# A change to a kernel

A Trainium2 kernel in Tile. Each change is traced through the code before it is run; then its result is given, and at the end why.

## The inputs

From the reference program:

~~~python
D_MODEL = 1024
BATCH = 1
SEQ = 1024
DEPTH = 1
CHUNK = 64
D_SHORT = D_MODEL
D_CONF = D_MODEL
SHORT_K = 3
CONF_K = 31
D_FF = -(-8 * D_MODEL // (3 * 256)) * 256
N_MOD = 6
EPS = 1e-6
LN_EPS = 1e-5
SPLITS = (D_SHORT, 2 * D_SHORT, 3 * D_SHORT,
          3 * D_SHORT + D_CONF, 3 * D_SHORT + 2 * D_CONF,
          3 * D_SHORT + 2 * D_CONF + D_MODEL)
D_IN = 3 * D_SHORT + 2 * D_CONF + 2 * D_MODEL
kernel_name = 'hybrid_shortconv_conformer_gated_block'
_drawn_inputs = setup_inputs
def setup_inputs(seed: int = 0) -> dict:
    key = jax.random.key(seed)
    ks = jax.random.split(key, 20)
    n = jax.random.normal
    d = D_MODEL
    return {
        'x': n(ks[0], (BATCH, SEQ, d), jnp.float32),
        'c': n(ks[1], (BATCH, d), jnp.float32),
        'w_ada': n(ks[2], (DEPTH, d, N_MOD * d), jnp.float32) * (0.5 * d ** -0.5),
        'b_ada': n(ks[3], (DEPTH, N_MOD * d), jnp.float32) * 0.02,
        'norm_mix_g': 1.0 + 0.05 * n(ks[4], (DEPTH, d), jnp.float32),
        'w_in': n(ks[5], (DEPTH, d, D_IN), jnp.float32) * d ** -0.5,
        'conv_short_w': n(ks[6], (DEPTH, SHORT_K, D_SHORT), jnp.float32) * SHORT_K ** -0.5,
        'w_short_out': n(ks[7], (DEPTH, D_SHORT, d), jnp.float32) * D_SHORT ** -0.5,
        'conv_conf_w': n(ks[8], (DEPTH, CONF_K, D_CONF), jnp.float32) * CONF_K ** -0.5,
        'conv_conf_b': n(ks[9], (DEPTH, D_CONF), jnp.float32) * 0.02,
        'conf_ln_g': 1.0 + 0.05 * n(ks[10], (DEPTH, D_CONF), jnp.float32),
        'conf_ln_b': n(ks[11], (DEPTH, D_CONF), jnp.float32) * 0.02,
        'w_conf_out': n(ks[12], (DEPTH, D_CONF, d), jnp.float32) * D_CONF ** -0.5,
        'w_o': n(ks[13], (DEPTH, d, d), jnp.float32) * d ** -0.5,
        'norm_ffn_g': 1.0 + 0.05 * n(ks[14], (DEPTH, d), jnp.float32),
        'w_ffn_in': n(ks[15], (DEPTH, d, 2 * D_FF), jnp.float32) * d ** -0.5,
        'w_ffn_out': n(ks[16], (DEPTH, D_FF, d), jnp.float32) * D_FF ** -0.5,
        'final_norm_g': 1.0 + 0.05 * n(ks[17], (d,), jnp.float32),
    }
def setup_inputs(seed=0):
    import zlib
    import numpy as np
    out = dict(_drawn_inputs(seed))
    spreads = {}
    factors = {'norm_mix_g': 3.012,
     'conv_conf_b': 25.169,
     'conf_ln_g': 46.514,
     'conf_ln_b': 64.0,
     'norm_ffn_g': 4.231}
    for name, (base, spread) in spreads.items():
        noise = np.random.default_rng([zlib.crc32(name.encode()), seed]).standard_normal(out[name].shape)
        drawn = base * np.exp(spread * noise) if base else spread * noise
        out[name] = __import__('jax').numpy.asarray(drawn.astype(out[name].dtype))
    for name, factor in factors.items():
        out[name] = (out[name] * factor).astype(out[name].dtype)
    return out
~~~

## The kernel

This version passes the check below. Parts that the changes do not touch are left out, as marked.

~~~python
from contextlib import ExitStack, contextmanager
import numpy as np
import concourse.bass as bass
import concourse.tile as tile
from concourse import mybir
from concourse._compat import with_exitstack
F32 = mybir.dt.float32
F32R = mybir.dt.float32r
AF = mybir.ActivationFunctionType
ALU = mybir.AluOpType
P = 128
D = 1024
T = 1024
H = 512
KC = D // P
DFF = 2816
FC = DFF // P
SK = 3
CK = 31
EPS = 1e-6
LN_EPS = 1e-5
V_GMIX, V_GFFN, V_GFIN, V_LNG, V_LNB, V_CB = (8 * i for i in range(6))
V_SW = 48
V_CW = V_SW + SK * KC
V_ADA = V_CW + CK * KC
NV = V_ADA + 48
ADA_ORDER = [b for k in range(KC) for b in (8 + k, k)] + list(range(16, 48))
LEAD = 7
GATES = 3
BEGUN = 2
WHOLE = 3
CLOCK = (10, 3, (5,), 9, 4)
KEPT = 3
SECOND = [*range(KC - KEPT, KC), *range(KC - KEPT)]
SQ_PARTS = (4, 2, 2)
X1_AT = 5
SUM_AT = (X1_AT + 1, 1)
AHEAD = 2
S2_AT = (2, 3, 4)
PAIRS = [
# ... lines 41 to 45 left out
CONV_FROM, CONV_DUALS = 1.0, 11.2
NORM_AT = (1, 2)
RSTD_AT = 3
LAG = 2
APART = 3
POOL_LAST = (1, 4, 7)
PRODUCTS = "1265734"
GROUPS = 3, 4, 4
FIRST = [sum(GROUPS[:g]) for g in range(len(GROUPS))]
PIECES = [(0, 512), (512, 256), (768, 256)]
LAST_PRODUCTS = "12674"
FILL = 248
@with_exitstack
def block_kernel(ctx: ExitStack, tc: tile.TileContext, x0, xT, c, vecs, ada, w_first, w_plain, w_duals,
                 w_short, w_conf, w_o, w_fi, w_fo0, w_fo1, outT):
    nc = tc.nc
    def pool(name, bufs, **kw):
        return ctx.enter_context(tc.tile_pool(name=name, bufs=bufs, **kw))
    def open_pool(name, bufs, stack=None, **kw):
        p = tc.tile_pool(name=name, bufs=bufs, reuse_waits="tile", **kw)
        return p, (stack.enter_context(p) if stack else p.__enter__())
    def close(*pools):
        for p, _ in reversed(pools):
            p.__exit__(None, None, None)
# ... lines 70 to 82 left out
    def ps_tile(name):
        return psp.tile([P, H], F32, tag="ps", name=name)
    def ps2_tile(name):
        return ps2p.tile([P, H], F32, tag="ps2", name=name)
    def hl_tile(name, dt=F32R):
        return tp.tile([P, H], dt, tag="t", name=name)
    def s_tile(name, dt=F32):
        return hl_tile(name, dt)
    def g_tile(name):
        return gsp.tile([P, H], F32, tag="gs", name=name)
    def f32(t):
        return t.bitcast(F32)
    halves = (slice(0, H), slice(H, T))
    nc.gpsimd.memset(fill.tile([P, FILL], F32, name="fill"), 0.0)
    vec = cp.tile([P, NV], F32, name="vec")
    cs = cp.tile([P, D], F32, name="cs")
    ones = cp.tile([P, P], F32, name="ones")
    nc.vector.memset(ones, 1.0)
    eps1 = cp.tile([P, 1], F32, name="eps1")
    nc.vector.memset(eps1, EPS)
    eps2 = cp.tile([P, 1], F32, name="eps2")
    nc.vector.memset(eps2, LN_EPS)
    mod = cp.tile([P, 48], F32, name="mod")
    naff1 = cp.tile([P, KC], F32, name="naff1")
    aff2 = cp.tile([P, KC], F32, name="aff2")
    ng = cp.tile([P, V_LNG], F32, name="ng")
    wsum = cp.tile([P, CK // 2 * KC], F32, name="wsum")
    def col(base, k):
        return vec[:, base + k : base + k + 1]
    def modc(i):
        return mod[:, i : i + 1]
    raws = [rawp] * 3 + [rawbp] * 2
    def raw_tile(n=1024, home=None):
        if home is None:
            raws.append(raws.pop(0))
        return (home or raws[-1]).tile([P, 1024], F32, tag="raw", name="raw")[:, :n]
    def load(src, n=1024, home=None):
        raw = raw_tile(n, home)
        with tc.issue_after(x1_load[0]) if x1_load else ExitStack():
            load.ins = nc.sync.dma_start(raw, src).ins
        return raw
    x1_load = []
    pool_los = []
    def weights(src, n=1024, after=(), lo_engine=nc.vector):
        return split_w(load(src, n), n, after, lo_engine)
    def split_w(raw, n, after=(), lo_engine=nc.vector):
        wh = whp.tile([P, 1024], F32R, tag="wh", name="wh")[:, :n]
        wl = wlp.tile([P, 1024], F32R, tag="wl", name="wl")[:, :n]
        with ExitStack() as order:
            for ins in after:
                order.enter_context(tc.issue_after(ins))
            hi = nc.scalar.copy(wh, raw)
            lo = lo_engine.tensor_tensor(wl, raw, f32(wh), ALU.subtract)
        split_w.hi, split_w.lo = hi.ins, lo.ins
        if n == T and lo_engine is nc.gpsimd:
            pool_los.append((hi.ins, lo.ins))
        return wh, wl
    def dual_units(mats, n, early=0, eng=nc.vector):
        a = {}
        def get(*blocks):
            for b in blocks:
                a[b] = load(mats[("11", "12", "21", "22").index(b)], n)
        def sums(which, after=None):
            if "1" in which:
                a["s1"] = a["22"] if early == 2 else raw_tile(n)
                eng.tensor_tensor(a["s1"], a["21"], a["22"], ALU.add)
            with tc.issue_after(after) if after else ExitStack():
                if "3" in which:
                    eng.tensor_tensor(a["21"], a["21"], a["11"], ALU.add)
                if "2" in which:
                    dual_units.ins = eng.tensor_tensor(a["11"], a["11"], a["s1"], ALU.add).ins
        def begin():
            with tc.issue_after(load.ins):
                get("21", "22")
            yield
            eng.tensor_tensor(a["22"], a["21"], a["22"], ALU.add)
            with tc.issue_after(load.ins):
                get("11")
            yield
            a["s2"] = s2p.tile([P, T], F32, tag="x1", name="s2")[:, :n]
            with tc.issue_after(mix.half_0):
                eng.tensor_tensor(a["s2"], a["11"], a["22"], ALU.add)
            yield
        def unit_begun(m):
            get(*{"1": ("11",), "2": ("12",), "5": ("21", "22"), "7": ("11", "12"), "4": ("22",)}.get(m, ()))
            if m == "5":
                sums("1")
            elif m == "7":
                sums("3")
                eng.tensor_tensor(a["12"], a["12"], a["s2"], ALU.add)
            return split_w(a[{"1": "11", "2": "12", "6": "s2", "5": "s1", "7": "21", "3": "12", "4": "22"}[m]], n, (), eng)
        def unit(m, after=None):
            if "s2" in a:
                return unit_begun(m)
            if early == 2:
                get(*{"1": ("11",), "2": ("12",), "6": ("21", "22", "11"), "3": ("12",), "4": ("22",)}.get(m, ()))
            elif early:
                get(*{"1": ("11",), "2": ("12", "21", "22", "11")}.get(m, ()))
            elif m == "1":
                get("11", "12", "21", "22")
            if m in "12":
                w = split_w(a["1" + m], n, (), eng)
                if eng is nc.gpsimd:
                    sums("13" if m == "1" else "2")
                return w
            if m == "6" and eng is not nc.gpsimd:
                sums("132", after)
            if m == "3":
                eng.tensor_tensor(a["12"], a["12"], a["11"], ALU.add)
            return split_w(a[{"6": "11", "5": "s1", "7": "21", "3": "12", "4": "22"}[m]], n, (), eng)
        return {m: (lambda *after, m=m: unit(m, *after)) for m in PRODUCTS} | {"begin": begin()}
    def apart_units(mats, eng, on_eng=PRODUCTS, after=None):
        a = {}
        def add(out, x, y):
            unit.eng.tensor_tensor(out, x, y, ALU.add)
            return out
        def get(b):
            return load(mats[("11", "12", "21", "22").index(b)])
        def unit(m):
            unit.eng = eng if m in on_eng else nc.gpsimd
            if m in "12":
                raw = get("1" + m)
            elif m == "6":
                for b in ("21", "22", "11"):
                    a[b] = get(b)
                with tc.issue_after(after()) if after else ExitStack():
                    a["s1"] = add(a["22"], a["21"], a["22"])
                    if "6" in on_eng:
                        raw = a["s2"] = add(raw_tile(), a["11"], a["s1"])
                    else:
                        a["s3"] = add(a["21"], a["21"], a["11"])
                        raw = a["s2"] = add(a["11"], a["11"], a["s1"])
            elif m == "7":
                raw = a["s3"] if "s3" in a else add(a["21"], a["21"], a["11"])
            elif m == "3":
                raw = get("12")
                add(raw, raw, a["s2"])
            else:
                raw = a["s1"] if m == "5" else get("22")
            return split_w(raw, 1024, (), unit.eng)
        return {m: (lambda m=m: unit(m)) for m in PRODUCTS}
    def added_units(mats):
        a = {}
        mat = dict(zip(("11", "12", "21", "22"), mats))
        def add(raw, b):
            nc.gpsimd.dma_start(raw, mat[b], accum_op=ALU.add)
            return raw
        def unit(m):
            if m == "6":
                a["s1"] = add(load(mat["22"]), "21")
                raw = a["s2"] = load(mat["11"])
                nc.vector.tensor_tensor(raw, raw, a["s1"], ALU.add)
            elif m == "7":
                raw = add(load(mat["21"]), "11")
            elif m == "3":
                raw = add(a["s2"], "12")
            else:
                raw = a["s1"] if m == "5" else load(mat[{"1": "11", "2": "12", "4": "22"}[m]])
            return split_w(raw, 1024)
        return {m: (lambda m=m: unit(m)) for m in PRODUCTS}
    plan = [None] * KC
    plan += [(w_plain[0], 1024)]
    n_duals = len(PAIRS) // 2
    win_units = [apart_units([w_duals[d, m] for m in range(4)], nc.vector, PRODUCTS if d == 0 else "125" if d == 1 else "12",
                             (lambda: t_split.ins) if d == 1 else None) for d in range(BEGUN + 1)]
    win_units += [dual_units([w_duals[d, m] for m in range(4)], 1024, eng=nc.gpsimd) for d in range(BEGUN + 1, n_duals)]
    win_order = [(BEGUN, m) for m in "12"] + [(d, m) for d in range(BEGUN + 1) for m in PRODUCTS[2:]]
    win_order += [(d, m) for d in range(BEGUN + 1, n_duals) for m in PRODUCTS]
    plan += [win_units[d][m] for d, m in win_order]
    ya_order = [(d, m) for m in "12" for d in range(2)] + [(d, m) for d in range(2) for m in PRODUCTS[2:]]
    ya_units = [added_units([w_short[d, m] for m in range(4)]) for d in range(2)]
    plan += [ya_units[d][m] for d, m in ya_order]
    plan += [(w[k], 1024) for w in (w_conf, w_o) for ks in (range(KC), SECOND[KEPT:]) for k in ks]
    ready = []
    def next_w(ahead=AHEAD):
        fetch(ahead + 1)
        return ready.pop(0)
    def fetch(n):
        while plan and len(ready) < n:
            unit = plan.pop(0)
            ready.append(unit() if callable(unit) else weights(*unit))
    def modulation(i, raw=None):
        if raw is None:
            raw = load(ada[i])
        else:
            nc.sync.dma_start(raw, ada[i])
        modulation_of(i, raw)
    def modulation_of(i, raw):
        b = ADA_ORDER[i]
        nc.vector.tensor_tensor_reduce(
            out=raw, in0=raw, in1=cs, scale=1.0, scalar=col(V_ADA, b),
            op0=ALU.mult, op1=ALU.add, accum_out=modc(b),
        )
    def affine(dst, k, sc, gains, g):
        nc.vector.scalar_tensor_tensor(
            out=dst[:, k : k + 1], in0=modc(sc + k), scalar=1.0, in1=gains[:, g + k : g + k + 1],
            op0=ALU.add, op1=ALU.mult,
        )
    def mm3(outs, wsl, w, xs, first, last, again=False):
        if w[1] is None:
            for ps, x in zip(outs, xs):
                mm3.ins = nc.tensor.matmul(ps, w[0][:, wsl], x, start=first, stop=last, skip_group_check=again).ins
            return
        wh, wl = w[0][:, wsl], w[1][:, wsl]
        for ps, (xh, xl) in zip(outs, xs):
            nc.tensor.matmul(ps, wh, xh, start=first, stop=False, skip_group_check=again)
            nc.tensor.matmul(ps, wh, xl, start=False, stop=False, skip_group_check=again)
        for ps, (xh, _) in zip(outs, xs):
            mm3.ins = nc.tensor.matmul(ps, wl, xh, start=False, stop=last, skip_group_check=again).ins
    def col_block(w, act, hs, name):
        outs = [ps_tile(f"{name}{h}") for h in hs]
        for k in range(KC):
            mm3(outs, slice(k * P, k * P + P), w, [act[k][h] for h in hs], k == 0, k == KC - 1)
        return outs
    def product(banks, m, t, evac=None, between=None, y_tile=ps2_tile, z_tile=ps_tile, onto=""):
        w = next_w()
        b = {"1": "x", "6": "x", "7": "x", "4": "x", "2": "y", "5": "z", "3": "z"}[m]
        n = len(t)
        for p in range(2):
            if (b, p) not in banks:
                banks[b, p] = {"x": ps_tile, "y": y_tile, "z": z_tile}[b](b)
            ps = banks[b, p]
            for k in range(n):
                c0 = (p * n + k) * P
                mm3([ps], slice(c0, c0 + P), w, [t[k]], m in "125" and m not in onto and k == 0, k == n - 1, m in "6734" + onto)
            if evac:
                evac(p, m, ps)
            if between and p == 0:
                between()
    def split(src, tile_of, name):
        hi, lo = tile_of(name + "h", dt=F32R), tile_of(name + "l", dt=F32R)
        nc.scalar.copy(hi, src)
        split.ins = nc.vector.tensor_tensor(lo, src, f32(hi), ALU.subtract).ins
        return hi, lo
    def t_pair(name):
        return hl_tile(name + "h"), hl_tile(name + "l")
    def t_split(src, hi, lo):
        t_split.act = nc.scalar.copy(hi, src).ins
        t_split.ins = nc.vector.tensor_tensor(lo, src, f32(hi), ALU.subtract).ins
    def minus(out, a, b):
        nc.vector.scalar_tensor_tensor(out=out, in0=a, scalar=-1.0, in1=b, op0=ALU.mult, op1=ALU.subtract)
    def rstd_start(ss, eps, name, n=H, tile_of=g_tile):
        r, t = tile_of(name + "r")[:, :n], tile_of(name + "t")[:, :n]
        ss = ss[:, :n]
        act = nc.scalar.activation(r, ss, AF.Abs_reciprocal_sqrt, bias=eps)
        return ss, eps, r, t, act.ins
    def rstd_end(ss, eps, r, t, exp):
        nc.vector.scalar_tensor_tensor(out=t, in0=r, scalar=-0.5, in1=r, op0=ALU.mult, op1=ALU.mult)
        nc.vector.scalar_tensor_tensor(out=t, in0=ss, scalar=eps, in1=t, op0=ALU.add, op1=ALU.mult)
        rstd_end.ins = nc.vector.scalar_tensor_tensor(out=r, in0=t, scalar=1.5, in1=r, op0=ALU.add, op1=ALU.mult).ins
        return r
    def rstd_square(begun):
        ss, eps, r, q, _ = begun
        nc.scalar.activation(q, r, AF.Square, scale=0.5 ** 0.5)
        return ss, r, q
    def rstd_negative(ss, r, q, t=None):
        t = q if t is None else t
        nc.vector.scalar_tensor_tensor(out=t, in0=ss, scalar=EPS, in1=q, op0=ALU.add, op1=ALU.mult)
        nc.vector.scalar_tensor_tensor(out=r, in0=t, scalar=1.5, in1=r, op0=ALU.subtract, op1=ALU.mult)
        return r
    def load_rsqrt(ins):
        with tc.issue_after(ins):
            act = nc.scalar.activation(cp.tile([P, 1], F32, name="rs"), ones[:, :1], AF.Abs_reciprocal_sqrt)
        load_rsqrt.ins = act.ins
    def modulate(src, r, scale, shift, name, begun=None, later=None):
        begin = nc.vector.scalar_tensor_tensor(
            out=src, in0=src if begun is None else begun, scalar=scale, in1=r, op0=ALU.mult, op1=ALU.mult
# ... lines 350 to 354 left out
        hi, lo = hl_tile(name + "h"), hl_tile(name + "l")
# ... lines 356 to 363 left out
        modulate.ins = begin.ins, act.ins, last.ins
        return hi, lo
    kept = []
    def first_w(k):
        w = next_w(min(AHEAD, KC - 1 - k))
        if k >= KC - KEPT:
            kept.append(w)
        return w
    def second_w(i):
        if i < KEPT:
            fetch(i)
            return kept.pop(0)
        return next_w()
    def first_operands(act, n=2):
        return [(second_w(i), act(i)) for i in range(n)]
    def row_blocks(act, n, name, ops, unit, joined=2, half_way=None, whole=LEAD):
        outs = [(ps_tile if o < 6 else ps2_tile)(f"{name}{o}") for o in range(n)]
        ops, first = list(ops), None
# ... lines 382 to 400 left out
    def squares_x(src, acc=None, clock=(), tile_of=g_tile):
# ... lines 402 to 411 left out
        squares_x.ins = act.ins, add.ins
        return acc
    def norm_start(acc, name, n=H, tile_of=g_tile, ss_tile=ps_tile):
        ss = ss_tile("ss")
        acc = acc if isinstance(acc, list) else [acc]
        for t in acc:
            norm_start.ins = nc.tensor.matmul(ss[:, :n], ones, t, start=t is acc[0], stop=t is acc[-1]).ins
        return rstd_start(ss, eps1, name, n, tile_of)
    u = []
    gate_dram = {(b, j): dram.tile([P, T], F32, name=f"gate_{b}{j}") for b in "ab" for j in range(KC)}
    def uc_tile(name, n=T + CK - 1, dt=F32):
        return ucp.tile([P, T + CK - 1], dt, tag="uc", name=name)[:, :n]
    def u_tile(j):
        t = uc_tile(f"u{j}")
        nc.vector.memset(t[:, : CK - 1], 0.0)
        return t
    def gate(b, j, h, ps):
        sig = g_tile("sig")
        nc.scalar.activation(sig, ps, AF.Sigmoid)
        nc.scalar.dma_start(gate_dram[b, j][:, halves[h]], sig)
    def keep_clock(ins, n, src=None, wide=False):
        t = ps2_tile("clock")
        lhs, src = (ones_r[:, :P], ones_r) if wide else (ones, ones if src is None else src[:, :P])
        for _ in range(n):
            with tc.issue_after(ins) if ins else ExitStack():
                ins = nc.tensor.matmul(t[:, : src.shape[-1]], lhs, src, start=True, stop=True).ins
        keep_clock.ins = ins
    hT = [[None, None] for _ in range(KC)]
    crow = diffp.tile([P, T + CK - 1], F32, tag="diff", name="diff")[:1, :D]
# ... lines 441 to 446 left out
    nc.scalar.activation(cp.tile([P, 1], F32, name="si"), ones[:, :1], AF.Silu)
# ... lines 448 to 463 left out
    keep_clock(keep_clock.ins, CLOCK[1], wide=True)
    acc, at = [], 0
    squares_x.ins = (load_rsqrt.ins,)
# ... lines 467 to 480 left out
    keep_clock(norm_start.ins, CLOCK[3], wide=True)
    rx_0 = rstd_square(rx_0)
    def lead_w(k):
        if k < WHOLE:
            return load(w_first[k], LEAD * P), None
        w = weights(w_first[k], LEAD * P, modulate.ins[:1])
        if k >= KC - KEPT:
            kept.append(w)
        return w
    def first_x():
# ... lines 491 to 496 left out
        keep_clock(keep_clock.ins, CLOCK[4], wide=True)
        nc.vector.scalar_tensor_tensor(out=y, in0=t, scalar=1.5, in1=y, op0=ALU.subtract, op1=ALU.mult)
        act = nc.vector.tensor_scalar(y, y, modc(0), None, ALU.add)
        with tc.issue_after(act.ins):
            begin = nc.vector.scalar_tensor_tensor(out=r, in0=t, scalar=1.5, in1=r, op0=ALU.subtract, op1=ALU.mult)
        rx_0 = r
        modulate.ins = begin.ins, act.ins, begin.ins
        return y
    def act_x(k, h=0):
        nonlocal rx_0, rx_1
        if h == 0:
            with ExitStack() as after:
                after.enter_context(tc.issue_after(squares_x.ins[1] if k in (0, X1_AT + 2) else modulate.ins[0]))
                if k == X1_AT + 2:
                    x1_load.append(act_x.last)
                    after.enter_context(tc.issue_after(x1_load[0]))
                for i in range(2 * k, 2 * k + 2):
                    modulation(i, ucp.tile([P, T + CK - 1], F32, tag="uc", name="ada")[:, :D])
            affine(naff1, k, 8, ng, V_GMIX)
            x[k, 0] = s_tile(f"x{k}0")
            if k == 0:
                return first_x()
        whole = h == 0 and k < WHOLE
        with tc.issue_after(los[-2]) if len(los) > 1 else ExitStack():
            hT[k][h] = modulate(x[k, h], rx_1 if h else rx_0, naff1[:, k : k + 1], modc(k),
                                None if whole else f"h{k}{h}", None if h else xin[k], shifts if h else None)
        if h:
            los.append(modulate.ins[2])
            for _ in range(len(shifts) if len(los) == KC else 2 * (len(los) > KEPT + 1)):
                with tc.issue_after(modulate.ins[1]):
                    shifts.pop(0)()
        if h == 0:
            if k == X1_AT:
                for i in range(KC):
                    x[i, 1] = s_tile(f"x{i}1")
                    act_x.last = nc.sync.dma_start(x[i, 1], xT[i, :, halves[1]]).ins
            elif k == X1_AT + 1:
                with tc.issue_after(modulate.ins[2]), tc.issue_after(modulate.ins[1]):
                    rx_1 = squares_x([x[i, 1] for i in range(KC)])
            elif k == X1_AT + 2:
                with tc.issue_after(modulate.ins[2]):
                    rx_1 = rstd_negative(*rx_1)
            if whole:
                return x[k, 0]
        return hT[k][h]
    los, shifts = [], []
    def sum_x1():
        nonlocal rx_1
        with tc.issue_after(mm3.ins), tc.issue_after(modulate.ins[1]):
            rx_1 = rstd_square(norm_start(rx_1, "rx1", ss_tile=ps2_tile))
        return norm_start.ins
    act_x.sum = sum_x1
    def again_w(i):
        if i < KEPT:
            return kept.pop(0)
        return next_w(1 if i < KC - 2 else AHEAD)
    rx_1 = None
    KH = KC // 2
    sc = [None] * KC
    q_dram = {}
    def q_store(j):
        q_dram[j] = dram.tile([P, T], F32, name=f"q{j}")
        nc.sync.dma_start(q_dram[j], sc[j])
    def short_conv(j, p, banks):
        sc[j] = uc_tile(f"sc{j}", T)
        for h, ps in enumerate(banks):
            nc.scalar.activation(ps, p[:, h * H : (h + 1) * H], AF.Copy, scale=col(V_SW, j))
        for h, ps in enumerate(banks):
            for s in range(1, SK):
                nc.vector.scalar_tensor_tensor(
                    out=ps if s < SK - 1 else sc[j][:, halves[h]], in0=p[:, h * H + s : (h + 1) * H + s],
                    scalar=col(V_SW + s * KC, j), in1=ps, op0=ALU.mult, op1=ALU.add,
                )
    reads = []
    def plus(out, ps, b):
        plus.ins = nc.vector.tensor_tensor(out, ps, b, ALU.add).ins
    def times(out, a, b):
        plus.ins = nc.vector.tensor_tensor(out, a, b, ALU.mult).ins
    def minus_times(out, a, b):
        plus.ins = nc.vector.scalar_tensor_tensor(out=out, in0=a, scalar=-1.0, in1=b, op0=ALU.mult, op1=ALU.mult).ins
    late = []
    def run_late(ins):
        with tc.issue_after(ins):
            while late:
                late.pop(0)()
    def win_evac(d, pairs, banks):
        st = [{} for _ in pairs]
# ... lines 584 to 596 left out
        def evac(i, m, ps):
            plus.ins = None
            read(i, m, ps)
            if plus.ins:
                reads.append((d + (2 * PRODUCTS.index(m) + i + 1) / (2 * len(PRODUCTS)), plus.ins))
        def read(i, m, ps):
# ... lines 603 to 625 left out
            elif m == "3":
# ... lines 627 to 636 left out
                else:
                    late.append(lambda: nc.scalar.activation(b, b, AF.Sigmoid))
            elif kind == "u":
                nc.scalar.activation(ps, ps, AF.Sigmoid, scale=-1.0)
                times(e["b"][0], ps, e["b"][0])
            elif kind == "p":
                minus_times(e["b"][0], ps, e["b"][0])
                late.append(lambda: short_conv(j, e["p"], [banks["x", p] for p in range(2)]))
            elif kind == "q":
                minus_times(sc[j + 1][:, halves[0]], ps, sc[j + 1][:, halves[0]])
                for n in range(2):
                    q_store(j + n)
            else:
                nc.scalar.activation(e["c"][0], ps, AF.Sigmoid, scale=-1.0)
                late.append(lambda: [nc.scalar.dma_start(gate_dram[g], t) for g, t in zip((j, *rest), e["t"])])
        return evac
    plan[:KC] = [lambda k=k: weights(w_first[k][:, : GATES * P], GATES * P, [modulate.ins[0]]) for k in SECOND[KEPT:]]
    win_banks = [{} for _ in range(BEGUN)]
    begun = [win_evac(d, PAIRS[2 * d : 2 * d + 2], win_banks[d]) for d in range(BEGUN)]
    m1 = diffp.tile([P, T + CK - 1], F32, tag="diff", name="m1")
    m1 = [m1[:, s] for s in halves] + [s_tile("m1") for _ in range(2)]
    def half_way(i, ps):
        with tc.issue_after(modulate.ins[1]):
            nc.scalar.copy(m1[i], ps)
    ops = ()
    for h in range(2):
        lead = row_blocks(act_x if h == 0 else lambda i: act_x(SECOND[i], 1), GATES if h else LEAD, "lead", ops,
                          again_w if h else lead_w, 1 + h, None if h else half_way, GATES)
        if h == 0:
            ops = [(again_w(i), xs) for i, xs in ((i, act_x(SECOND[i], 1)) for i in range(3))]
        if h:
            for k in range(WHOLE):
                with tc.issue_after(modulate.ins[2]):
                    hT[k][0] = split(x[k, 0], hl_tile, f"h{k}0")
        for j, ps in enumerate(lead):
            if j < GATES:
                gate("b", j, h, ps)
            else:
                begun[(j - GATES) // 2]((j - GATES) % 2, "2", ps)
    th = {m: [None] * KH for m in PRODUCTS}
    for k in range(KH):
        (b11, b12), (b21, b22) = ((x[i, 0], x[i, 1]) for i in (k, k + KH))
        th["1"][k], th["2"][k], th["3"][k] = hT[k][0], hT[k + KH][0], hT[k + KH][1]
        nc.vector.tensor_tensor(b11, b11, b12, ALU.subtract)
        t2 = hl_tile("t2", dt=F32)
        minus(t2, b11, b22)
        minus(b21, t2, b21)
        if k == 0:
            nc.vector.tensor_tensor(b12, b22, b12, ALU.subtract)
        th["6"][k] = t_pair("t2")
        t_split(t2, *th["6"][k])
    x1_load.clear()
    for h, ps in enumerate(col_block(next_w(), hT, (0, 1), "gb")):
        gate("b", GATES, h, ps)
    fetch(AHEAD + 1)
    ring = [[ps_tile("bank") for _ in range(2)] for _ in "xyz"]
    for n, banks in enumerate(win_banks):
        banks.update({(b, p): ring[i][p] for b, i in (("x", n), ("z", 1 - n)) for p in range(2)})
    for p in range(2):
        nc.scalar.copy(win_banks[0]["x", p], m1[p])
    for m, i, h in (("5", 0, 0), ("7", 0, 1), ("4", KH, 0)):
        for k in range(KH):
            if m == "7" and k:
                nc.vector.tensor_tensor(x[k, 1], x[k + KH, 1], x[k, 1], ALU.subtract)
            th[m][k] = t_pair("t")
            t_split(x[k + i, h], *th[m][k])
    reads.append((0.0, t_split.ins))
    tq = {m: [None] * KH for m in PRODUCTS}
    b = {}
    def q_load(i, h):
        for k in range(KH):
            b[i, h, k] = g_tile("q01") if (i, h) == (0, 1) else hl_tile(f"q{i}{h}")
            nc.sync.dma_start(f32(b[i, h, k]), q_dram[k + KH * i][:, halves[h]])
    def q_split(m):
        for k in range(KH):
            if m in "123":
                src = lo = b["123".index(m) > 0, m == "3", k]
                hi = hl_tile(f"q{m}h")
            else:
                src = b[m, k]
                hi, lo = t_pair(f"q{m}")
            nc.scalar.copy(hi, f32(src))
            with tc.issue_after(reads[-1][1]):
                nc.vector.tensor_tensor(lo, f32(src), f32(hi), ALU.subtract)
            tq[m][k] = hi, lo
    def q_sum(m):
        for k in range(KH):
            b11, b12, b21, b22 = (f32(b[i, h, k]) if (i, h, k) in b else None for i in range(2) for h in range(2))
            b[m, k] = b[0, 1, k] if m == "7" else hl_tile(f"q{m}", F32)
            with tc.issue_after(reads[-1][1]):
                if m == "7":
                    nc.vector.tensor_tensor(b12, b22, b12, ALU.subtract)
                elif m == "5":
                    nc.vector.tensor_tensor(b[m, k], b11, b12, ALU.subtract)
                elif m == "6":
                    minus(b[m, k], b["5", k], b22)
                else:
                    minus(b[m, k], b["6", k], b21)
    q_steps = [
        lambda: q_load(0, 1), lambda: [q_load(0, 0), q_sum("5")], lambda: [q_load(1, 1), q_split("1")],
        lambda: q_load(1, 0), lambda: q_sum("6"), lambda: [q_sum("4"), q_split("2")], lambda: q_split("6"),
        lambda: [q_split("5"), q_sum("7")], lambda: q_split("7"), lambda: q_split("3"), lambda: q_split("4"),
    ]
    taps = vec[:, V_CW : V_CW + CK // 2 * 2 * KC].rearrange("p (j two k) -> p j two k", two=2, k=KC)
    with tc.issue_after(modulate.ins[0]):
        nc.vector.tensor_tensor(wsum.rearrange("p (j k) -> p j k", k=KC), taps[:, :, 0], taps[:, :, 1], ALU.add)
    cv_dram = [dram.tile([P, T], F32, name=f"cv{j}") for j in range(KC)]
    NE = (T + CK - 1) // 2
    TAPS = CK // 2 * 3 + 2
    def conv_at(j):
        return CONV_FROM + j * CONV_DUALS / KC
    def lo_at(t):
        at = 5 * (t - 1) if t < BEGUN + 1 else 5 * BEGUN + 7 * (t - BEGUN - 1)
        return pool_los[min(int(at) + 5, len(pool_los) - 1)]
    def read_at(t):
        return max((r for r in reads if r[0] <= t), key=lambda r: r[0])[1]
    def conv(j):
        eo = u[j].rearrange("p (n two) -> p n two", two=2)
        ev, od = eo[:, :, 0], eo[:, :, 1]
        diff = diffp.tile([P, T + CK - 1], F32, tag="diff", name="diff")
        d, e = diff[:, :NE], diff[:, NE : 2 * NE - 1]
        with tc.issue_after(read_at(conv_at(j))):
            nc.vector.tensor_tensor(d, ev, od, ALU.subtract)
            nc.vector.tensor_tensor(e, ev[:, 1:], od[:, : NE - 1], ALU.subtract)
        a0, a1 = ps2_tile("c0"), ps2_tile("c1")
        n = 0
        def tap(out, src, s, wt, acc):
            nonlocal n
            n += 1
            with tc.issue_after(read_at(conv_at(j + n / TAPS))):
                tap.ins = nc.vector.scalar_tensor_tensor(
                    out=out, in0=src[:, s : s + H], scalar=wt, in1=acc, op0=ALU.mult, op1=ALU.add
                ).ins
# ... lines 770 to 777 left out
            tap(eo[:, :H, 0] if s == CK // 2 else a0, d, s, col(V_CW + 2 * s * KC, j), a0)
    def add_conv(j):
        hi, lo = lo_at(conv_at(j + 1))
        with tc.issue_after(hi):
            nc.scalar.dma_start(cv_dram[j], u[j][:, :T])
        with tc.issue_after(lo):
            for h in range(2):
                nc.gpsimd.tensor_tensor(tot[h], tot[h], u[j][:, halves[h]], ALU.add)
    cv = []
    tot = [hl_tile(f"tot{h}", dt=F32) for h in range(2)]
    for t in tot:
        nc.gpsimd.memset(t, 0.0)
    def ln_mean():
        mu = []
        for h in range(2):
            mps = ps2_tile("mu")
            nc.tensor.matmul(mps, ones, tot[h], start=True, stop=True)
            mu.append(hl_tile(f"mu{h}", dt=F32))
            nc.scalar.activation(mu[h], mps, AF.Copy, scale=1.0 / D)
        return mu
    sqs = [None, None]
    def ln_square(j):
        cv.append(uc_tile(f"cv{j}", T))
        nc.sync.dma_start(cv[j], cv_dram[j])
        for h in range(2):
            nc.vector.tensor_tensor(cv[j][:, halves[h]], cv[j][:, halves[h]], mu[h], ALU.subtract)
            sq = g_tile("sq")
            nc.scalar.activation(sq, cv[j][:, halves[h]], AF.Square, scale=1.0 / 32.0)
            if j == 0:
                sqs[h] = sq
            else:
                nc.vector.tensor_tensor(sqs[h], sqs[h], sq, ALU.add)
    def ln_rstd(sqs):
        rs = []
        for h in range(2):
            var = ps2_tile("var")
            nc.tensor.matmul(var, ones, sqs[h], start=True, stop=True)
            rs.append(rstd_start(var, eps2, f"rl{h}"))
        return [rstd_end(*r) for r in rs]
    win_banks.append({(b, p): ring[i][p] for b, i in (("x", 2), ("y", 1), ("z", 0)) for p in range(2)})
    win_banks += [{(b, p): ring[(d + i) % 3][p] for i, b in enumerate("xyz") for p in range(2)}
                  for d in range(BEGUN + 1, n_duals)]
    win_evacs = begun + [win_evac(d, PAIRS[2 * d : 2 * d + 2], win_banks[d]) for d in range(BEGUN, n_duals)]
    for d, m in win_order:
        if d == n_duals - 1 and m == PRODUCTS[0]:
            q_steps.pop(0)()
        if d + 1 < BEGUN and m == PRODUCTS[-1]:
            for p in range(2):
                nc.scalar.copy(win_banks[d + 1]["x", p], m1[2 * (d + 1) + p])
        product(win_banks[d], m, th[m], win_evacs[d], onto="2")
        if d == n_duals - 1:
            q_steps.pop(0)()
    while late:
        late.pop(0)()
    zs = {}
    def act_b(k, h):
        z = cv[k][:, halves[h]]
        with ExitStack() as order:
            if len(ma) > 2 * KC:
                order.enter_context(tc.issue_after(ma["ins"]))
            nc.vector.tensor_tensor(z, z, rl[h], ALU.mult)
        nc.scalar.activation(z, z, AF.Silu, bias=col(V_LNB, k), scale=col(V_LNG, k))
        zs[k, h] = split(z, s_tile, "zs")
    def load_b(i):
        loaded.append((i, load(ada[i])))
        if len(loaded) > 1:
            with tc.issue_after(split.ins):
                modulation_of(*loaded.pop(0))
    order_b = [(k, 0) for k in range(KC)] + [(k, 1) for k in SECOND]
    def next_b(i):
        if i + 1 < 2 * KC:
            act_b(*order_b[i + 1])
        load_b(16 + i)
        return zs[order_b[i]]
# ... lines 852 to 858 left out
        def out(i, row, h, op, ps):
            j = 4 * d + 2 * i + row
            ga = g_tile("ga")
            nc.sync.dma_start(ga, gate_dram["a", j][:, halves[h]])
            ma[j, h] = s_tile(f"ma{j}{h}")
            op(ma[j, h], ps, ga)
            ma["ins"] = plus.ins
# ... lines 866 to 889 left out
        product(ya_banks[d], m, tq[m], ya_evacs[d], onto="2")
# ... lines 891 to 900 left out
    def join(o, h, g):
        nc.vector.tensor_tensor(g, g, ma[o, h], ALU.add)
        mg[o][h] = split(g, hl_tile, f"mg{o}{h}")
# ... lines 904 to 919 left out
    x1_dram = [dram.tile([P, T], F32, name=f"x1_dram{j}") for j in range(KC)]
    def mix(i, h):
# ... lines 922 to 925 left out
        if h == 0:
            x1[j] = ucp.tile([P, T + CK - 1], F32, tag="uc", name=f"x1{j}")[:, :T]
# ... lines 928 to 939 left out
    def h2_of(k, h, r2, hi_lo=None):
        t = x1[k][:, halves[h]]
        nc.vector.scalar_tensor_tensor(out=t, in0=t, scalar=aff2[:, k : k + 1], in1=r2, op0=ALU.mult, op1=ALU.mult)
        if hi_lo:
            hi, lo = hi_lo
            nc.scalar.activation(hi, t, AF.Identity, bias=modc(24 + k))
            nc.vector.scalar_tensor_tensor(
                out=lo, in0=t, scalar=modc(24 + k), in1=f32(hi), op0=ALU.add, op1=ALU.subtract
            )
        nc.scalar.activation(t, t, AF.Identity, bias=modc(24 + k))
        return t
    ts = {m: [None] * (KC // 2) for m in PRODUCTS}
    def norm_2_first():
        r2 = rstd_end(*norm_start(sums[0], "r2"))
        for k in range(KC):
            ts["12"[k // KH]][k % KH] = hl = t_pair(f"h2{k}")
            h2_of(k, 0, r2, hl)
    t2 = []
    def norm_2_half(k, r2):
        h2_of(k, 1, r2)
        b22 = h2_of(k + KH, 1, r2)
        b11, b12 = (x1[k][:, s] for s in halves)
        nc.vector.tensor_tensor(b11, b11, b12, ALU.subtract)
        t2.append(hl_tile("t2", dt=F32))
        minus(t2[k], b11, b22)
        ts["6"][k] = t_pair("t2")
        t_split(t2[k], *ts["6"][k])
# ... lines 967 to 981 left out
        norm_2_sums.ins = t_split.ins
    N_IN = FC // 2
    EARLY = [2, 2, 1] + [0] * (N_IN - 3)
# ... lines 985 to 1020 left out
    def in_tile(d, m):
        if m == "1" or (m == "6" if d == 0 else m == "5" and d > 1):
            return g_tile("g" + m)
        return hl_tile("g" + m, dt=F32) if d == 0 else gip.tile([P, H], F32, tag="g", name="g" + m)
    first_4 = []
    @contextmanager
    def behind(d, *what):
        with ExitStack() as order:
            if d == 0:
                for ins in what:
                    order.enter_context(tc.issue_after(ins))
            yield
    def in_evac(d):
        def evac(p, m, ps):
# ... lines 1035 to 1053 left out
            else:
                t = gip.tile([P, H], F32, tag="g", name="g4")
# ... lines 1056 to 1061 left out
    def store(key, src):
        hid_dram[key] = dram.tile([P, T], F32R, name="hid" + "_".join(map(str, key)))
        if key[0] == N_IN - 1:
            hl = t_pair("hid")
            t_split(src, *hl)
            for t, s in zip(hl, halves):
                nc.gpsimd.dma_start(hid_dram[key][:, s], t)
            return
        s = stagep.tile([P, T], F32R, tag="stage", name="stage")
        t_split(src, s[:, :H], s[:, H:])
        nc.gpsimd.dma_start(hid_dram[key], s)
    def hid_set(d):
# ... lines 1074 to 1077 left out
        t2 = gip.tile([P, H], F32, tag="g", name="t2")
# ... lines 1079 to 1089 left out
    def t_load(key):
        hl = t_pair("t")
        for t, s in zip(hl, halves):
            nc.gpsimd.dma_start(t, hid_dram[key][:, s])
        return hl
    to = {}
    def group_load(g, m):
        to[g, m] = [t_load((FIRST[g] + i, m)) for i in range(GROUPS[g])]
    def in_product(d, m, between=None):
        late = EARLY[d] == 1
        if late and m == "2":
            for p in range(2):
                in_evac(d)(p, "1", in_banks[d]["x", p])
        product(in_banks[d], m, ts[m], None if late and m == "1" else in_evac(d), between,
                z_tile=ps2_tile if d in (0, 2) else ps_tile)
        if d == N_IN - 1:
            group_load(0, m)
    ss = ps_tile("ss")
    r2 = None
    def norm_2_start():
        nonlocal r2
        r2 = norm_start(sums[1], "r2", ss_tile=lambda name: ss)
# ... lines 1112 to 1116 left out
    for i, (d, m) in enumerate(in_order[5:]):
# ... lines 1118 to 1130 left out
        if m == PRODUCTS[-1]:
            if 2 <= d < 6:
                with tc.issue_after(in_evac.ins):
                    for b in range(40 + 2 * (d - 2), 42 + 2 * (d - 2)):
                        modulation(b, x1aps[b % 2].tile([P, T], F32, tag="x1", name="ada"))
# ... lines 1136 to 1140 left out
            if d == N_IN - 2:
                close(phase_2.pop())
                x1bp = open_pool("x1b", 3, side="right", stack=ctx)[1]
                x1 = {j: (x1aps[j] if j < 2 else x1bp).tile([P, T], F32, tag="x1", name=f"x1{j}") for j in (0, 1, 4, 5, 2)}
# ... lines 1145 to 1148 left out
    ng2 = cp.tile([P, KC], F32, name="ng2")
    nc.vector.tensor_scalar(ng2, mod[:, 40:48], -1.0, None, ALU.mult)
    def last_loads():
        close(*phase_2)
        x1cp = open_pool("x1c", 3, stack=ctx)[1]
        for j in (3, 6, 7):
            x1[j] = x1cp.tile([P, T], F32, tag="x1", name=f"x1{j}")
            nc.gpsimd.dma_start(x1[j], x1_dram[j])
    def out_evac(d):
        def evac(p, m, ps):
            low = m in "574"
            j = 2 * d + p + 4 * low
            dst = x1[j][:, halves[m in "6537"]]
            nc.vector.scalar_tensor_tensor(
                out=dst, in0=ps, scalar=ng2[:, j : j + 1] if low else modc(40 + j), in1=dst, op0=ALU.mult, op1=ALU.add
            )
        return evac
    def last_units(mats, first):
        a, homes = {}, dict(zip(("11", "12", "21", "22"), (rawp, rawbp, rawp, rawp) if first else (rawap, rawp, rawp, rawp)))
        def add(out, x, y):
            nc.vector.tensor_tensor(out, x, y, ALU.add)
        def unit(m):
            if m == "1":
                for i, (b, home) in enumerate(homes.items()):
                    a[b] = load(mats[i], home=home)
            if m == "6":
                if not first:
                    split_5()
                a["s1"] = raw_tile(home=rawbp)
                add(a["s1"], a["21"], a["22"])
                add(a["21"], a["21"], a["11"])
                add(a["11"], a["11"], a["s1"])
            w = split_w(a[{"1": "11", "2": "12", "6": "11", "7": "21", "4": "22", "5": "s1", "3": "12"}[m]], 1024)
            if m == "6":
                add(a["12"], a["12"], a["11"])
            return w
        return {m: (lambda m=m: unit(m)) for m in PRODUCTS} | {"a": a}
    def split_5():
        for p in range(2):
            w5.append(t_pair("w5"))
            t_split(last[0]["a"]["s1"][:, p * H : (p + 1) * H], *w5[p])
    w5 = []
    FINAL = len(GROUPS) - 1
# ... lines 1192 to 1212 left out
    LAST = len(PIECES) - 1
    def wide_tile(name):
        return hl_tile(name, dt=F32)
    def on_pool(i, j):
        return i < LAST or j in POOL_LAST
    def piece_done(i, j):
        nonlocal norm, acc
        at, n = PIECES[i]
# ... lines 1221 to 1241 left out
    def last_evac(d, i):
        at, n = PIECES[i]
        def evac(p, m, ps):
            low = m in "574"
            j = 2 * d + p + 4 * low
            dst = x1[j][:, slice(at, at + n) if i else halves[m in "67"]]
            last_evac.ins = nc.vector.scalar_tensor_tensor(
                out=dst, in0=ps, scalar=ng2[:, j : j + 1] if low else modc(40 + j), in1=dst, op0=ALU.mult, op1=ALU.add
            ).ins
            if m in "2453":
                piece_done(i, j)
        return evac
    def piece_product(banks, d, m, i):
        at, n = PIECES[i]
# ... lines 1256 to 1266 left out
    def piece_sum(i, j):
        with tc.issue_after(last_evac.ins):
            nc.vector.tensor_tensor(sqs[0], sqs[0], sqs[j], ALU.add)
    def piece_scale(i, rf):
        at, n = PIECES[i]
# ... lines 1272 to 1289 left out
    def piece_norm(i, parts):
        n = PIECES[i][1]
        ss, r, q = (t[:, :n] for t in (ps_tile("ss"), wide_tile("rf"), wide_tile("rq")))
        for part in parts:
            nc.tensor.matmul(ss, ones, part, start=part is parts[0], stop=part is parts[-1])
        rstd_start(ss, eps1, "rf", n, lambda name: r)
        nc.scalar.activation(q, r, AF.Square, scale=0.5 ** 0.5)
        return ss, r, q
    def piece_rstd(i, ss, r, q):
        n = PIECES[i][1]
        t = ps2_tile("rft")[:, :n]
        nc.vector.scalar_tensor_tensor(out=t, in0=ss, scalar=EPS, in1=q, op0=ALU.add, op1=ALU.mult)
        out = ps2_tile("rf")[:, :n] if i == LAST else r
        nc.vector.scalar_tensor_tensor(out=out, in0=t, scalar=1.5, in1=r, op0=ALU.subtract, op1=ALU.mult)
        return out
# ... lines 1305 to 1318 left out
def _chunks(v):
    return v.reshape(-1, P).T
def _cols(w, blocks):
    w = w.reshape(KC, P, -1, P).transpose(2, 1, 0, 3)
    return np.ascontiguousarray(w[blocks]).reshape(len(blocks), P, KC * P)
def _duals(w, rows, ks):
    w = w.reshape(w.shape[0] // P, P, -1, P)
    n = len(rows[0]) // 2
    return np.stack([
        w[list(k)][:, :, list(r)].reshape(len(k), P, n, 2, P).transpose(2, 1, 3, 0, 4).reshape(n, P, -1)
        for r in rows for k in ks
    ], axis=1)
def kernel(**inputs):
# ... lines 1332 to 1343 left out
    at = {"u": lambda m: (vc[m], gl[m]), "p": lambda m: (cc[m], vs[m]), "q": lambda m: (bs[m], bs[m + 1]),
          "g": lambda *gs: [(ga if b == "a" else gb)[m] for b, m in gs]}
# ... lines 1346 to 1348 left out
    def out_duals(g):
        ks = [range(2 * FIRST[g] + n, 2 * (FIRST[g] + GROUPS[g]), 2) for n in range(2)]
        return _duals(w_fo, [range(4), range(4, 8)], ks)
# ... lines 1352 to 1369 left out
    for name, a in arrays.items():
        feeds[f"in_{name}"] = np.ascontiguousarray(a)
        args.append(nc.dram_tensor(f"in_{name}", a.shape, F32, kind="ExternalInput").ap())
    args.append(nc.dram_tensor("outT", (KC, P, T), F32, kind="ExternalOutput").ap())
# ... lines 1374 to 1379 left out
~~~

## The check

Each version is built for the chip and then run in the instruction-level simulator with its race detector on. The run must end, and the outputs must be finite and agree with the reference within bounds. A version can fail by a data race, a semaphore race, a deadlock, NaN or inf, wrong values, a read of memory that it has not written, or a refusal by the build. The simulator fills memory that was never written with NaN and refuses most reads of bytes that still belong to an earlier tile. Tile gives a tile its slot at its first write; tiles of one tag take their slots in the order in which the code first writes them, while other ready work may be reordered; a deadlock over slots is found when the kernel is built.

## Change 1, to the kernel above

~~~diff
--- before.py
+++ after.py
@@ -211,7 +211,8 @@
                         raw = a["s2"] = add(raw_tile(), a["11"], a["s1"])
                     else:
                         a["s3"] = add(a["21"], a["21"], a["11"])
-                        raw = a["s2"] = add(a["11"], a["11"], a["s1"])
+                        with tc.issue_after(split_w.lo):
+                            raw = a["s2"] = add(a["11"], a["11"], a["s1"])
             elif m == "7":
                 raw = a["s3"] if "s3" in a else add(a["21"], a["21"], a["11"])
             elif m == "3":
@@ -241,7 +242,7 @@
             return split_w(raw, 1024)
         return {m: (lambda m=m: unit(m)) for m in PRODUCTS}
     plan = [None] * KC
-    plan += [(w_plain[0], 1024)]
+    plan += [lambda: weights(w_plain[0], 1024, [modulate.ins[1]])]
     n_duals = len(PAIRS) // 2
     win_units = [apart_units([w_duals[d, m] for m in range(4)], nc.vector, PRODUCTS if d == 0 else "125" if d == 1 else "12",
                              (lambda: t_split.ins) if d == 1 else None) for d in range(BEGUN + 1)]
@@ -311,7 +312,7 @@
                 between()
     def split(src, tile_of, name):
         hi, lo = tile_of(name + "h", dt=F32R), tile_of(name + "l", dt=F32R)
-        nc.scalar.copy(hi, src)
+        split.act = nc.scalar.copy(hi, src).ins
         split.ins = nc.vector.tensor_tensor(lo, src, f32(hi), ALU.subtract).ins
         return hi, lo
     def t_pair(name):
@@ -522,9 +523,6 @@
                                 None if whole else f"h{k}{h}", None if h else xin[k], shifts if h else None)
         if h:
             los.append(modulate.ins[2])
-            for _ in range(len(shifts) if len(los) == KC else 2 * (len(los) > KEPT + 1)):
-                with tc.issue_after(modulate.ins[1]):
-                    shifts.pop(0)()
         if h == 0:
             if k == X1_AT:
                 for i in range(KC):
@@ -549,7 +547,7 @@
     def again_w(i):
         if i < KEPT:
             return kept.pop(0)
-        return next_w(1 if i < KC - 2 else AHEAD)
+        return next_w(1 if i < KC - 1 else 0)
     rx_1 = None
     KH = KC // 2
     sc = [None] * KC
@@ -665,16 +663,22 @@
         if h == 0:
             ops = [(again_w(i), xs) for i, xs in ((i, act_x(SECOND[i], 1)) for i in range(3))]
         if h:
+            fetch(1)
             for k in range(WHOLE):
                 with tc.issue_after(modulate.ins[2]):
                     hT[k][0] = split(x[k, 0], hl_tile, f"h{k}0")
+            fetch(AHEAD + 1)
         for j, ps in enumerate(lead):
             if j < GATES:
-                gate("b", j, h, ps)
+                with tc.issue_after(split.act) if h else ExitStack():
+                    gate("b", j, h, ps)
             else:
                 begun[(j - GATES) // 2]((j - GATES) % 2, "2", ps)
     th = {m: [None] * KH for m in PRODUCTS}
     for k in range(KH):
+        with tc.issue_after(modulate.ins[1]):
+            for i in (k, k + KH):
+                shifts[SECOND.index(i)]()
         (b11, b12), (b21, b22) = ((x[i, 0], x[i, 1]) for i in (k, k + KH))
         th["1"][k], th["2"][k], th["3"][k] = hT[k][0], hT[k + KH][0], hT[k + KH][1]
         nc.vector.tensor_tensor(b11, b11, b12, ALU.subtract)
@@ -692,15 +696,16 @@
     ring = [[ps_tile("bank") for _ in range(2)] for _ in "xyz"]
     for n, banks in enumerate(win_banks):
         banks.update({(b, p): ring[i][p] for b, i in (("x", n), ("z", 1 - n)) for p in range(2)})
-    for p in range(2):
-        nc.scalar.copy(win_banks[0]["x", p], m1[p])
-    for m, i, h in (("5", 0, 0), ("7", 0, 1), ("4", KH, 0)):
-        for k in range(KH):
-            if m == "7" and k:
-                nc.vector.tensor_tensor(x[k, 1], x[k + KH, 1], x[k, 1], ALU.subtract)
-            th[m][k] = t_pair("t")
-            t_split(x[k + i, h], *th[m][k])
-    reads.append((0.0, t_split.ins))
+    def more_operands():
+        for p in range(2):
+            nc.scalar.copy(win_banks[0]["x", p], m1[p])
+        for m, i, h in (("5", 0, 0), ("7", 0, 1), ("4", KH, 0)):
+            for k in range(KH):
+                if m == "7" and k:
+                    nc.vector.tensor_tensor(x[k, 1], x[k + KH, 1], x[k, 1], ALU.subtract)
+                th[m][k] = t_pair("t")
+                t_split(x[k + i, h], *th[m][k])
+        reads.append((0.0, t_split.ins))
     tq = {m: [None] * KH for m in PRODUCTS}
     b = {}
     def q_load(i, h):
@@ -784,9 +789,7 @@
             for h in range(2):
                 nc.gpsimd.tensor_tensor(tot[h], tot[h], u[j][:, halves[h]], ALU.add)
     cv = []
-    tot = [hl_tile(f"tot{h}", dt=F32) for h in range(2)]
-    for t in tot:
-        nc.gpsimd.memset(t, 0.0)
+    tot = []
     def ln_mean():
         mu = []
         for h in range(2):
@@ -824,7 +827,13 @@
         if d + 1 < BEGUN and m == PRODUCTS[-1]:
             for p in range(2):
                 nc.scalar.copy(win_banks[d + 1]["x", p], m1[2 * (d + 1) + p])
-        product(win_banks[d], m, th[m], win_evacs[d], onto="2")
+        with tc.issue_after(mm3.ins) if (d, m) == (0, "6") else ExitStack():
+            product(win_banks[d], m, th[m], win_evacs[d], onto="2")
+        if (d, m) == win_order[0]:
+            more_operands()
+            for h in range(2):
+                tot.append(hl_tile(f"tot{h}", dt=F32))
+                nc.gpsimd.memset(tot[h], 0.0)
         if d == n_duals - 1:
             q_steps.pop(0)()
     while late:
~~~

### Trace

1. The diff, hunk by hunk.
 - `apart_units`: the `s2` add of unit "6", Pool branch, goes under `issue_after(split_w.lo)`; raw tiles.
 - `plan`: the `w_plain[0]` entry becomes a lambda whose split is ordered after `modulate.ins[1]`; tags `wh`, `wl`.
 - `split`: records `split.act`.
 - `act_x`: the loop popping `shifts` goes.
 - `again_w`: prefetch depth 1, then 0 at the last trip.
 - After the h=1 lead: `fetch(1)` before the three splits, `fetch(AHEAD + 1)` after; h=1 gates follow `split.act`.
 - `th` loop: the eight shifts are called by index.
 - `more_operands`: wraps the `m1` copies into `ring[0]`, 24 `t` tiles and the first `reads` entry.
 - `tot`: becomes an empty list, filled later.
 - Main loop: product (0,"6") goes behind `mm3.ins`; `more_operands()` and `tot` come after the first product.

2. Hunk 1. Which engine does the edge act on? `unit.eng = eng if m in on_eng else nc.gpsimd`; "6" is on Pool only for d=1 ("125") and d=2 ("12"). For d=1 the previous `split_w` is (0,"4"), whose `lo` is on Vector, and `issue_after` binds only instructions on the named instruction's engine, so the Pool add gets no edge. For d=2 the previous unit is (1,"4"), with `lo` on Pool: the edge points to an earlier Pool instruction. That `lo` needs a `wl` slot freed by an earlier product, and none of those products reads the d=2 `s2`. The edge cannot form a cycle through the printed lines.

3. Hunk 2 and the fetch hunks, run by hand. After `plan[:KC] = [...]` the plan holds five first weights, then the lambda, then (2,"1"), (2,"2"), (0,"6"), (0,"5"), and so on.
 - Trips i=0..2 pop `kept`.
 - i=3: `fetch(2)` readies two and pops one. i=4, 5, 6 add one each; after i=6 one remains.
 - i=7: `next_w(0)` is `fetch(1)`, which finds one and pops it. `ready` is empty.
 - `fetch(1)` readies `w_plain`; `fetch(3)` adds (2,"1") and (2,"2").
 - `col_block(next_w(), ...)` pops `w_plain`, as required; the next `fetch(AHEAD + 1)` adds (0,"6").
 The weight sequence and the `raw_tile` rotation order are what they were. The lambda is evaluated when the last h=1 `modulate` has set `modulate.ins`, so the name is bound.

4. Do the prefetched weights have slots before the gates run? The `wh` and `wl` slots come from lead weights, released by the h=1 lead matmuls. Those need h=1 operands and `ps` banks from the h=0 lead, all traced earlier. At most three weights are ready, the same depth `next_w()` had. `load` still sees `x1_load` non-empty for (2,"2"), which adds an order on SP after an earlier x load. Nothing there points forward.

5. Shifts. Each h=1 `modulate` gets `shifts` as `later`; its body is left out, so the closure's content is not visible. The h=1 calls run through `SECOND` = 5,6,7,0,1,2,3,4, three for `ops` and the rest through `row_blocks` (left out). With no pops the list keeps that order, if one is appended per call. Formerly, `len(los)` of 5, 6, 7 popped two each and 8 popped the rest: 8 in all, which agrees with one per call. In the `th` loop k=0 calls i=0 and 4 (indices 3 and 7), k=1 calls 1 and 5 (4 and 0), k=3 calls 3 and 7 (6 and 2). Each is called once.

6. Is any x[i,1] read before its shift that needs it? The first arithmetic uses are `b11 - b12`, `minus(t2, b11, b22)` and the k=0 `b22 - b12`, all after the call for the same k and k+4. `more_operands` comes later still. The h=1 `modulate` readers of the unshifted tile are traced earlier, and Tile keeps write-after-read order. No value changes.

7. Gates. `gate("b", j, 1, ps)` waits for `split.act`, the high copy of x[2,0]. Could that copy wait for a `t` slot that only a later step frees? The slot count is left out. Yet `hT[0..2][0]` are read by `col_block(next_w(), hT, (0, 1), "gb")`, which also holds every other `hT` pair alive, so these six tiles already had to be placed before "gb". The gates themselves release only `ps` and take `gs`; no split input comes from them. So the chain is splits, gates, `ps` released, gb: acyclic.

8. PSUM ring. Formerly `ring[0]` was written first, by the `m1` copies. Now `ring[2]` (x of d=2) is first, and whatever `evac` puts in `ring[1]` (body left out); `ring[0]` follows. The physical banks therefore permute. Product (0,"6") has start=False on `win_banks[0]["x"]` = `ring[0]`: are the bits set under the new bank? The PSUM page of the Trainium skill states that a matmul without first_mm adds only where the bit is set and that Scalar writes leave the bits alone. `gb` matmuls cover all 512 columns of two `ps` banks, and the lead's outputs are `[P, H]` tiles in the `ps` tag up to six (the matmuls are in the left-out `row_blocks`). The narrow 128-column `keep_clock` matmuls, which would clear the rest of a bank, go to `ps2`. On the printed lines the seeds survive wherever `ring[0]` lands.

9. Is `ring[0]` read before the copies? (2,"1") uses x=`ring[2]`; (2,"2") uses y=`ring[1]`; z=`ring[0]` waits for (2,"5"), after d=0 and d=1. The copies in `more_operands` precede (0,"6") in the trace, so Tile orders copy, then accumulate. `m1[0]` and `m1[1]` lie in a `diff` tile, and conv's `diff` tiles come with later products; that tile stays live until the copies.

10. Operands. (2,"1") reads `th["1"]` and (2,"2") `th["2"]`, both from `hT`; `th["6"]` is made in the `th` loop. "5", "7" and "4" are first consumed at (0,"5"), after `more_operands`. The 24 `t` tiles followed by two `tot` tiles keep their order; only tiles that `evac` might take for (2,"1") could cut in, and that body is left out.

11. Edge on (0,"6"). `mm3.ins` is the last matmul of (2,"2"), on the PE. (2,"2") needs `ring[1]`, which d=0 first touches with "5". The edge runs backwards in trace order and closes no loop.

12. `reads` and `tot`. `read_at` takes a maximum by key, so appending (0.0, ...) after the first product alters nothing once it is present; conv needs u, made in later evacuations. `tot` is indexed in `add_conv` and `ln_mean`, both after conv, when two tiles have been appended and memset by Pool on SBUF, a legal target. `h` rebound by that loop is not read by printed closures, which take their own.

13. Weighing. No certain fault appears. The riskiest new access is the accumulation of (0,"6") onto `ring[0]`, newly placed in other banks; `nc.scalar.copy(win_banks[0]["x", p], m1[p])` inside `more_operands()` precedes it in the trace and the full-width earlier matmuls leave the bits set. What remains is possible slot trouble in the unseen `evac` and `modulate`. The forecast is that the version passes.

Verdict before the run: it passes the check (chance of passing: 83 in 100).

### Result

The version passed the check.

## Why change 1 passed

A near version deadlocked:

~~~text
DeadlockException: Deadlock detected!
Tile tl_959 (needed by I-961, InstTensorTensor from kernel.py::322) is waiting for a slot of tag 't' of pool 't' (bufs=58); all of that tag's slots are held by h00h_721, h00l_722, h10h_725, h10l_726, h20h_729, h20l_730, h30h_302, h30l_303, h40h_343, h40l_344, h41h_693, h41l_694, h50h_363, h50l_364, h51h_550, h51l_551, h60h_445, h60l_446, h61h_555, h61l_556, h70h_515, h70l_516, h71h_560, h71l_561, t2h_761, t2h_771, t2h_781, t2h_791, t2l_762, t2l_772, t2l_782, t2l_792, th_911, th_915, th_919, th_923, th_927, th_932, th_937, th_942, th_946, th_950, th_954, th_958, tl_912, tl_916, tl_920, tl_924,  [cut]
[cut]
~~~

From that version to this one:

~~~diff
--- before.py
+++ after.py
@@ -790,7 +790,5 @@
                 nc.gpsimd.tensor_tensor(tot[h], tot[h], u[j][:, halves[h]], ALU.add)
     cv = []
-    tot = [hl_tile(f"tot{h}", dt=F32) for h in range(2)]
-    for t in tot:
-        nc.gpsimd.memset(t, 0.0)
+    tot = []
     def ln_mean():
         mu = []
@@ -834,4 +832,7 @@
         if (d, m) == win_order[0]:
             more_operands()
+            for h in range(2):
+                tot.append(hl_tile(f"tot{h}", dt=F32))
+                nc.gpsimd.memset(tot[h], 0.0)
         if d == n_duals - 1:
             q_steps.pop(0)()
~~~

Tag `t` is where this could most easily have broken. The rule, from the Tile facts and the message, is that tiles of one tag are first written in code order, and `t` has bufs=58.

Throughout the win products the operands keep 24 tiles of `hT`, 8 of "6" and 24 of "5", "7" and "4": 56 of 58. In the near version `tot` was created and memset before the main loop, while `more_operands()` ran after the first product, so two slots went to `tot` first. At the last split, I-961, the tiles were 24 + 8 + 12 `th` + 11 `tl` = 55. Two `tot` and the source `x[7, 0]` make 58; these three are likely, since the list is cut. The source is read by I-961 itself, so no slot frees for `tl_959`. No `m1` stands in the printed part, likely because "6", "5", "7" and "3" could already run and the copy released it.

Here `tot.append(hl_tile(f"tot{h}", dt=F32))` follows `more_operands()`. Once the `m1` tiles are released, `tl_959` takes the 57th slot, `x[7, 0]` is released, and 56 + 2 fit. Before change 1, the inline splits also stood ahead of `tot`.

On a chip. No chip run of this version is shown, and a pass in the simulator leaves that open.

The trace in hindsight. Step 10 came nearest to deciding the case: "The 24 `t` tiles followed by two `tot` tiles keep their order" is the order that matters, but it counted no slots and did not see that the order was the safeguard. Step 13 placed the remaining slot risk "in the unseen `evac` and `modulate`" and ranked the `ring[0]` accumulation first; the near run shows the tight place in printed lines. The recounts of steps 3 and 5 (five weights, eight shifts) hold. Steps 5, 8 and 10 lean on left-out bodies. The pass settles, for the simulator, the doubts of steps 7 to 9 about gates, bits and seeds.

To carry over. When a change moves a block of tile writes to a later point, check which other tiles of the same tag now get their first write ahead of it, and count held slots at the block's last write, including the source tile that this write itself still reads.
